# A change to a kernel

A Trainium2 kernel in raw Bass. Each change is traced through the code before it is run; then its result is given, and at the end why.

## The inputs

From the reference program:

~~~python
D_MODEL = 1024
BATCH = 1
SEQ = 128
DEPTH = 2
DEC_BATCH = 1
DEC_SEQ = 128
PAST_LEN = 128
GRID_W = 64
MIX_WIDTH = D_MODEL
HEAD_DIM = 64
ATT_WIDTH = MIX_WIDTH // 2
N_ATT_HEADS = ATT_WIDTH // HEAD_DIM
N_KV_HEADS = N_ATT_HEADS // 4
ML_WIDTH = MIX_WIDTH - ATT_WIDTH
N_ML_HEADS = 4
ML_HEAD_DIM = ML_WIDTH // N_ML_HEADS
MLSTM_CHUNK = 64
Q_BLOCK = 128
ROPE_BASE = 10000.0
N_EXPERTS = 16
N_EXPERT_GROUPS = 4
EXPERTS_PER_GROUP = N_EXPERTS // N_EXPERT_GROUPS
TOP_K = 2
D_EXPERT = 512
EPS = 1e-6
IN_WIDTHS = (ATT_WIDTH, N_KV_HEADS * HEAD_DIM, N_KV_HEADS * HEAD_DIM,
             ML_WIDTH, ML_WIDTH, ML_WIDTH, ML_WIDTH, 2 * N_ML_HEADS, 2 * N_ML_HEADS)
D_IN = sum(IN_WIDTHS)
kernel_name = 'hybrid_mlstm_gqa_grouped_moe_diffusion_step'
_drawn_inputs = setup_inputs
def setup_inputs(seed: int = 0) -> dict:
    key = jax.random.key(seed)
    ks = jax.random.split(key, 26)
    nrm = lambda k, shape, s=1.0: jax.random.normal(k, shape, jnp.float32) * s
    L = DEPTH
    return {
        'x_prompt': nrm(ks[0], (BATCH, SEQ, D_MODEL)),
        'x_sample': nrm(ks[1], (DEC_BATCH, DEC_SEQ, D_MODEL)),
        'c': nrm(ks[2], (DEC_BATCH, D_MODEL)),
        'cache_k': nrm(ks[3], (DEC_BATCH, L, PAST_LEN, N_KV_HEADS, HEAD_DIM)),
        'cache_v': nrm(ks[4], (DEC_BATCH, L, PAST_LEN, N_KV_HEADS, HEAD_DIM)),
        'state_C': nrm(ks[5], (DEC_BATCH, L, 2, N_ML_HEADS, ML_HEAD_DIM, ML_HEAD_DIM), 0.3),
        'state_n': nrm(ks[6], (DEC_BATCH, L, 2, N_ML_HEADS, ML_HEAD_DIM), 0.3),
        'state_m': nrm(ks[7], (DEC_BATCH, L, 2, N_ML_HEADS), 0.5),
        'c_ctx': nrm(ks[8], (D_MODEL,)),
        'w_mod': nrm(ks[9], (L, D_MODEL, 6 * D_MODEL), 0.5 * D_MODEL ** -0.5),
        'b_mod': nrm(ks[10], (L, 6 * D_MODEL), 0.02),
        'g_mix': 1.0 + nrm(ks[11], (L, D_MODEL), 0.1),
        'g_ffn': 1.0 + nrm(ks[12], (L, D_MODEL), 0.1),
        'w_in': nrm(ks[13], (L, D_MODEL, D_IN), D_MODEL ** -0.5),
        'b_igate': nrm(ks[14], (L, 2, N_ML_HEADS), 0.1),
        'b_fgate': jnp.linspace(3.0, 6.0, N_ML_HEADS, dtype=jnp.float32) + nrm(ks[15], (L, 2, N_ML_HEADS), 0.1),
        'g_q': 1.0 + nrm(ks[16], (L, HEAD_DIM), 0.1),
        'g_k': 1.0 + nrm(ks[17], (L, HEAD_DIM), 0.1),
        'g_mh': 1.0 + nrm(ks[18], (L, ML_WIDTH), 0.1),
        'w_out': nrm(ks[19], (L, MIX_WIDTH, D_MODEL), MIX_WIDTH ** -0.5),
        'w_router': nrm(ks[20], (D_MODEL, N_EXPERTS), D_MODEL ** -0.5),
        'b_router': nrm(ks[21], (N_EXPERTS,), 0.01),
        'w_e_gate': nrm(ks[22], (L, N_EXPERTS, D_MODEL, D_EXPERT), D_MODEL ** -0.5),
        'w_e_up': nrm(ks[23], (L, N_EXPERTS, D_MODEL, D_EXPERT), D_MODEL ** -0.5),
        'w_e_down': nrm(ks[24], (L, N_EXPERTS, D_EXPERT, D_MODEL), D_EXPERT ** -0.5),
    }
def setup_inputs(seed=0):
    import zlib
    import numpy as np
    out = dict(_drawn_inputs(seed))
    spreads = {}
    factors = {'g_q': 5.595, 'state_m': 2.681}
    for name, (base, spread) in spreads.items():
        noise = np.random.default_rng([zlib.crc32(name.encode()), seed]).standard_normal(out[name].shape)
        drawn = base * np.exp(spread * noise) if base else spread * noise
        out[name] = __import__('jax').numpy.asarray(drawn.astype(out[name].dtype))
    for name, factor in factors.items():
        out[name] = (out[name] * factor).astype(out[name].dtype)
    return out
~~~

## The kernel

This version passes the check below. Parts that the changes do not touch are left out, as marked.

~~~python
from contextlib import ExitStack
import numpy as np
import concourse.bass as bass
from concourse import mybir
F32 = mybir.dt.float32
I32 = mybir.dt.int32
BF16 = mybir.dt.bfloat16
ALU = mybir.AluOpType
ACT = mybir.ActivationFunctionType
AX_X = mybir.AxisListType.X
P = 128
D = 1024
KD = D // P
DEPTH = 2
NB = 2
# ... lines 16 to 23 left out
E = 16
GROUPS = 4
F = 512
KF = F // P
EPS = 1e-6
ROPE_BASE = 10000.0
SLOTS = 64
PAIRS = E // 2
MOD = 6 * D
MODC = MOD // P
# ... lines 34 to 37 left out
WB = 512
MOD_SLOTS = MOD // WB
ROWS_L = MODC + KD + KD + MH + 8
A_GMIX, A_GFFN, A_GMH, A_N0 = MODC, MODC + KD, MODC + 2 * KD, MODC + 2 * KD + MH
C_ID, C_KEEP, C_BEFORE, C_COS, C_SIN, C_IOTA, C_TIE, C_END = 0, 128, 384, 512, 576, 640, 640 + TOK, 656 + TOK
SPILLS = TOK // SLOTS - 1
ROW_LOADS, SMALL_LOADS, LAYER_LOADS, STATE_OUTS = 5, 10, 3, 4
SPLIT = 6
R_LOG, R_E, R_SEL, R_T, R_IN2, R_W, R_GS, R_MASK, R_G, R_POS, R_X = range(11)
def shape_constants():
# ... lines 48 to 53 left out
    half = HD // 2
# ... lines 55 to 58 left out
    out[:, C_SIN:C_SIN + HD] = np.concatenate([-np.sin(row), np.sin(row), -np.sin(col), np.sin(col)], 1)
# ... lines 60 to 65 stand in the diff
    plan = {}
    def put(key, bank, signalled=True):
        plan[key] = (bank, uses[bank], fulls[bank])
        uses[bank] += 1
        fulls[bank] += signalled
    put("cond", 7)
    for l in range(DEPTH):
# ... lines 73 to 79 stand in the diff
            put((key, l), rot[0] % 4)
# ... lines 81 to 109 left out
            turn(("C", h))
# ... lines 111 to 118 stand in the diff
        for i in range(4):
            turn(("tok", i))
        put(("router", l), 6)
        put(("pos", l), 6)
# ... lines 123 to 129 stand in the diff
            put((("y", i), l), 4 + i)
    for r in range(4):
        put(("out", r), r)
# ... lines 133 to 138 stand in the diff
    plan = {}
    def put(key):
        nonlocal n
# ... lines 142 to 155 stand in the diff
            put(("expert", l, i))
        n += RING * (PAIRS - 1)
    return plan
def build(nc, t):
    banks, weights = bank_plan(), weight_plan()
    with ExitStack() as ctx:
        def sem(name):
            return ctx.enter_context(nc.semaphore(name))
        def sb(name, shape, dt=F32, where=ctx):
            return where.enter_context(nc.sbuf_tensor(name, shape, dt))
        ps = [ctx.enter_context(nc.psum_tensor(f"ps{i}", [P, 512], F32)) for i in range(8)]
        ring = sb("ring", [P, RING, KD * WB])
        cst = sb("cst", [P, C_END])
        ones = sb("ones", [P, P])
# ... lines 170 to 176 stand in the diff
        wg = sb("wg", [P, DEPTH, KD, NG])
# ... lines 178 to 188 left out
        att = sb("att", [P, 4, 24])
# ... lines 190 to 196 stand in the diff
        count_i = sb("count_i", [P, DEPTH], I32)
        ident = cst[:, C_ID:C_ID + P]
        keep = cst[:, C_KEEP:C_KEEP + 2 * P].rearrange("p (d t) -> p d t", d=2)
        before = cst[:, C_BEFORE:C_BEFORE + P]
        with ExitStack() as mixer:
# ... lines 202 to 213 left out
            prob = sb("prob", [P, 12 * 256], where=mixer)
            pT1 = sb("pT1", [P, 4, 2, 2, P], where=mixer)
            W = sb("W", [P, 2, MH, NB, P], where=mixer)
# ... lines 217 to 222 stand in the diff
        rows = prob[0:64, 0:8 * P].rearrange("p (i b t) -> p i b t", i=4, b=NB)
        scans = prob[0:64, 8 * P:18 * P].rearrange("p (b q t) -> p b q t", b=NB, q=5)
        inter_s = pT1.ap().rearrange("p i j k t -> p (i j k t)")[:, 0:4 * (MD + 1)].rearrange("p (n d e) -> p n d e", n=2, d=2)
        with ExitStack() as experts:
            sq2 = sb("sq2", [P, KD, TOK], where=experts)
            htok = sb("htok", [P, NB, D], where=experts)
            pick = sb("pick", [P, NB, E, SLOTS], where=experts)
# ... lines 230 to 237 stand in the diff
            cmpb = sb("cmpb", [P, 8, 4, 4], where=experts)
# ... lines 239 to 243 left out
        xtok = ring[:, 5, 0:NB * D].rearrange("p (b d) -> p b d", b=NB)
        otok = sq2[:, :, :].rearrange("p k t -> p (k t)").rearrange("p (b d) -> p b d", b=NB)
        rowsin = prob[0:ROWS_L, 0:DEPTH * P].rearrange("p (l c) -> p l c", l=DEPTH)
        condr = prob[0:2 * KD, 1024:1024 + P]
        conde = prob[0:2 * KD, 1280:1280 + P]
# ... lines 249 to 255 stand in the diff
        layer_in, state_out = sem("layer_in"), sem("state_out")
# ... lines 257 to 269 left out
        y_out, kv_out, m0_clear, eps_set = sem("y_out"), sem("kv_out"), sem("m0_clear"), sem("eps_set")
        def full(eng, key):
            bank, _, n = banks[key]
            eng.wait_ge(bank_full[bank], n + 1)
            return ps[bank]
        def taken(eng, *keys):
# ... lines 276 to 281 stand in the diff
# ... lines 282 to 287 left out
            def step(ins):
                note(ins)
                settle()
# ... lines 291 to 297 left out
        def per_col(ap, width):
            return ap.unsqueeze(len(ap.shape)).broadcast_to([*ap.shape, width])
        def repeat(ap, n):
            return ap.unsqueeze(1).broadcast_to([ap.shape[0], n, *ap.shape[1:]])
        block = ctx.enter_context(nc.Block())
        @block.sync
        def _(sp):
# ... lines 305 to 308 left out
            w_up = t["w_e_up"].rearrange("l e (k p) n -> l e p k n", p=P)
# ... lines 310 to 326 stand in the diff
                    expert_read(key[1], key[2], PAIRS - 1)
                else:
                    full(sp, ((key[0], 1), key[1]))
            def load(key, src, width=WB):
                slot, _, last = weights[key]
                if last is not None:
                    was_read(last)
                elif slot == RING - 1:
# ... lines 335 to 351 stand in the diff
# ... lines 352 to 375 left out
        def _(pe):
            def begin(key):
                bank, n, _ = banks[key]
                if n > 0:
                    pe.wait_ge(bank_read[bank], n)
                return ps[bank]
            def done(key, ins):
                ins.then_inc(bank_full[banks[key][0]], 1)
            def landed(key, p=0):
                slot, n, _ = weights[key]
# ... lines 386 to 400 stand in the diff
# ... lines 401 to 404 left out
            pe.wait_ge(const_in, 16)
            pe.wait_ge(ones_set, 1)
# ... lines 407 to 416 stand in the diff
                bank = begin(("x", r))
                for k in range(4):
# ... lines 419 to 433 stand in the diff
# ... lines 434 to 463 left out
                def max_rows(d):
                    for i in range(2):
                        bank = begin((("mrow", d, i), l))
                        for j in range(2):
                            r = 32 * d + 2 * i + j
                            mm = pe.matmul(bank[:, j * TOK:(j + 1) * TOK], ident[0:64, r:r + 1].broadcast_to([64, P]),
# ... lines 470 to 484 stand in the diff
                        taken(pe, ((ready, b), l))
# ... lines 486 to 489 left out
                for b in range(NB):
                    bank = begin((("ST", b), l))
                    taken(pe, (("mkT", b), l), (("mqT", b), l))
                    for h in range(MH):
# ... lines 494 to 500 stand in the diff
# ... lines 501 to 505 left out
                    for g in range(NKV):
# ... lines 507 to 509 left out
                        for i, src in enumerate(blocks):
                            at = (g * len(blocks) + i) * P
                            for half in range(2):
# ... lines 513 to 519 stand in the diff
# ... lines 520 to 526 left out
                for par in range(2):
                    bank = begin((f"s0{par}", l))
                    for j in range(4):
# ... lines 530 to 536 stand in the diff
# ... lines 537 to 585 left out
                for h in range(MH):
                    bank = begin((("C", h), l))
                    for d in range(2):
# ... lines 589 to 595 stand in the diff
                for b in range(NB):
                    bank = begin((("mlT", b), l))
                    pe.wait_ge(ml_ready, NB * l + b + 1)
# ... lines 599 to 605 stand in the diff
# ... lines 606 to 637 left out
                def gather(p, half):
                    pe.wait_ge(bank_read[0], 2 * p + (base[0] + half))
                    for k in range(4):
                        for b in range(NB):
                            c = (4 * half + k) * P
                            mm = pe.matmul(ps[0][:, k * P:(k + 1) * P], htok[:, b, c:c + P],
# ... lines 644 to 695 stand in the diff
                gather(0, 1)
# ... lines 697 to 756 left out
            for r in range(4):
# ... lines 758 to 761 left out
                done(("out", r), mm)
# ... lines 763 to 779 stand in the diff
# ... lines 780 to 800 left out
            def normalise(l, which, ready, square):
# ... lines 802 to 805 left out
# ... lines 806 to 812 stand in the diff
                                             scale=amp[:, l % 2, which, k, b:b + 1],
                                             bias=modc[:, l % 2, 3 * KD * which + k, b:b + 1])
                ins.then_inc(h_ready, 1)
            for l in range(DEPTH):
# ... lines 817 to 921 left out
                def pick_out(p, half):
# ... lines 923 to 940 stand in the diff
# ... lines 941 to 949 left out
            for r in (0, 2):
                bank = full(act, ("out", r))
                act.activation(otok[:, r // 2, (r % 2) * 512:(r % 2 + 1) * 512], bank[:, :], ACT.Copy).then_inc(free(("out", r)), 1)
        @block.vector
        def _(dve):
# ... lines 955 to 957 left out
# ... lines 958 to 992 stand in the diff
# ... lines 993 to 1006 left out
            for l in range(DEPTH):
# ... lines 1008 to 1054 left out
                def gaps(d):
                    for i in range(2):
                        key = (("mrow", d, i), l)
                        bank = full(dve, key)
                        for j in range(2):
                            for b in range(NB):
                                h, c = 2 * i + j, j * TOK + b * P
                                ins = dve.tensor_scalar(W[:, d, h, b, :], bank[:, c:c + P], qc[:, b, 0, d * MH + h:d * MH + h + 1],
# ... lines 1063 to 1072 stand in the diff
                    ins = dve.tensor_reduce(qk_r[:, b, :], qkr[:, b, :].rearrange("p (h d) -> p h d", d=HD), AX_X, ALU.add)
                ins.then_inc(qk_ssq, 1)
                for b in range(NB):
                    key = (("mqT", b), l)
                    if b == 0:
# ... lines 1078 to 1094 left out
                        for half in range(2):
                            pieces = [a.rearrange("p h (r s i) -> p h r s i", r=2, s=2) for a in (turned, heads)]
                            sin = cst[:, C_SIN:C_SIN + HD].rearrange("p (r s i) -> p r s i", r=2, s=2)
                            ins = dve.tensor_tensor(pieces[0][:, :, :, half, :], pieces[1][:, :, :, 1 - half, :],
# ... lines 1099 to 1102 left out
                    dve.tensor_copy(mqT[:, b, :, :].rearrange("p h t -> p (h t)"), bank[:, :]).then_inc(free(key), 1)
                dve.wait_ge(decay_ready, 2 * (l + 1))
                for b in range(NB):
                    key = (("ST", b), l)
                    bank = full(dve, key)
                    for d in range(2):
# ... lines 1109 to 1118 stand in the diff
                    bank = full(dve, key)
# ... lines 1120 to 1123 left out
                def shares(i):
# ... lines 1125 to 1129 left out
                    dve.tensor_tensor(p, p, per_col(att[:, 0, 4 * i:4 * i + heads], 512 // heads), ALU.mult).then_inc(prob_ready, 1)
                peak(0)
                for i in range(6):
# ... lines 1133 to 1138 stand in the diff
                    bank = full(dve, key)
                    dve.tensor_copy(dst, bank[:, :]).then_inc(free(key), 1)
                key = ("o0", l)
                bank = full(dve, key)
                dve.tensor_copy(cat[:, 0:4, 0:P], bank[:, :].rearrange("p (k t) -> p k t", k=4)).then_inc(free(key), 1)
                dve.wait_ge(layer_in, 16 * LAYER_LOADS * (l + 1))
                dve.tensor_copy(C0[:, :, MD:MD + 1], cols[:, l, A_N0:ROWS_L].unsqueeze(2)).then_inc(c0_ready, 1)
                taken(dve, (("mo", 0), l), (("mo", 1), l))
                step(dve.tensor_scalar(og[:, :, :], og[:, :, :], 1.0, None, ALU.add))
# ... lines 1148 to 1163 left out
                for h in range(MH):
                    key = (("num", 0, h), l)
                    bank = full(dve, key)
                    dve.tensor_copy(num[:, 0, h, :, :].rearrange("p d e -> p (d e)"), bank[:, 0:2 * (MD + 1)]).then_inc(free(key), 1)
                for h in range(MH):
# ... lines 1169 to 1171 left out
                    dve.tensor_tensor(num[:, 1, h, :, :].rearrange("p d e -> p (d e)"), bank[:, 0:2 * (MD + 1)],
# ... lines 1173 to 1178 stand in the diff
                dve.tensor_copy(ncol[:, :], Cn[:, :, MD]).then_inc(n_ready, 1)
# ... lines 1180 to 1183 left out
                dve.tensor_copy(nst[:, :], bank[0:8, 0:P]).then_inc(free(key), 1)
                key = (("mlT", 1), l)
                bank = full(dve, key)
                for h in range(MH):
                    ins = dve.tensor_scalar(cat[:, MH + h, P:2 * P], bank[:, h * P:(h + 1) * P],
# ... lines 1189 to 1196 stand in the diff
                    return rt[:, i, lo:hi]
# ... lines 1198 to 1239 left out
                for b in range(NB):
                    ins = dve.tensor_tensor(pick[:, b, :, :], repeat(cst[:, C_IOTA:C_IOTA + SLOTS], E),
                                            per_col(r(R_POS, b * E, (b + 1) * E), SLOTS), ALU.is_equal)
                ins.then_inc(pick_ready, 1)
                for i in (1, 3):
                    key = (("scat", i), l)
                    bank = full(dve, key)
# ... lines 1247 to 1267 stand in the diff
                    n = SPILLS * e + c + 1
                    dve.wait_ge(spill_turn[l], n)
                    for b in range(NB):
                        one = rt[:, R_POS, bass.ds(e + b * E, 1)].broadcast_to([P, SLOTS])
                        ins = dve.tensor_tensor(spick[:, b, :], cst[:, bass.ds(c * SLOTS + (C_IOTA + SLOTS), SLOTS)], one,
# ... lines 1273 to 1373 left out
~~~

## The check

Each version is built for the chip and then run in the instruction-level simulator with its race detector on. The run must end, and the outputs must be finite and agree with the reference within bounds. A version can fail by a data race, a semaphore race, a deadlock, NaN or inf, wrong values, a read of memory that it has not written, or a refusal by the build. The simulator fills memory that was never written with NaN and refuses most reads of bytes that still belong to an earlier tile. The race detector takes semaphore waits and drains, with what follows from them, as order. Queue order serves between TensorE's matmuls and transposes, except in the row-tile case below; on another engine it does not order a compute instruction's write after an earlier compute instruction's read, whatever the distance. It also counts as data races, when nothing orders them, two engines on one PSUM bank and 32-partition quadrant, reads included; two matmuls from different row tiles of one tiling mode into one bank and quadrant; and two Pool instructions in which different Q7 cores both read or both write the same 16 partitions, the cores being counted from each operand's start partition. A wait on an engine's compute instruction covers its earlier compute instructions. Most reads of SBUF or PSUM bytes last written under another tensor's name are refused, padding included.

## Change 1, to the kernel above

~~~diff
--- before.py
+++ after.py
@@ -60,6 +60,9 @@
     out[:, C_IOTA:C_IOTA + TOK] = np.arange(TOK)[None, :]
     out[:, C_TIE:C_TIE + 16] = (np.arange(4)[None, :] < np.arange(4)[:, None]).reshape(1, 16)
     return out
+def later_modulation(l):
+    own = [(l, i) for i in range(4, MOD_SLOTS)]
+    return own + [(l + 1, i) for i in range(4)] if l + 1 < DEPTH else own
 def bank_plan():
     uses = [0] * 8
     fulls = [0] * 8
@@ -73,7 +76,8 @@
         put(("rows", l), 6)
     for r in range(4):
         put(("x", r), r)
-    put(("mod", 0), 7, signalled=False)
+    put(("mod", 0, 0), 7, signalled=False)
+    put(("modT", 0, 0), 7)
     for l in range(DEPTH):
         rot = [0]
         def turn(key):
@@ -111,8 +115,10 @@
         turn("nT")
         for b in range(NB):
             turn(("mlT", b))
-        if l + 1 < DEPTH:
-            put(("mod", l + 1), 7, signalled=False)
+        for ll, i in later_modulation(l):
+            if i % 4 == 0:
+                put(("mod", ll, i // 4), 7, signalled=False)
+                put(("modT", ll, i // 4), 7)
         for i in range(4):
             turn(("mix", i))
         put(("ssq2", l), 6)
@@ -123,7 +129,7 @@
         for i in range(4):
             put((("scat", i), l), 4 + i)
         plan["moe", l], plan["moe_full", l] = list(uses), list(fulls)
-        for bank, n in enumerate((2 * PAIRS, 2 * PAIRS, PAIRS, PAIRS)):
+        for bank, n in enumerate((2 * PAIRS, 2 * PAIRS, 2 * PAIRS, PAIRS)):
             uses[bank] += n
             fulls[bank] += n
         for i in range(4):
@@ -133,6 +139,12 @@
     return plan
 PROJ = {"mk": (1280, 512), "mq": (768, 512), "mv": (1792, 512), "aq": (0, 512), "akv": (512, 256),
         "mo": (2304, 512)}
+def stream(l):
+    rest = [("mod", *block) for block in later_modulation(l)]
+    keys = []
+    for g in PROJ:
+        keys += [(g, l), rest.pop(0)]
+    return keys + rest
 def weight_plan():
     n = 0
     last = [None] * RING
@@ -142,14 +154,11 @@
         plan[key] = (n % RING, n // RING, last[n % RING])
         last[n % RING] = key
         n += 1
-    for i in range(MOD_SLOTS):
+    for i in range(4):
         put(("mod", 0, i))
     for l in range(DEPTH):
-        for g in PROJ:
-            put((g, l))
-        if l + 1 < DEPTH:
-            for i in range(MOD_SLOTS):
-                put(("mod", l + 1, i))
+        for key in stream(l):
+            put(key)
         for i in range(2):
             put(("out", l, i))
         for i in range(RING):
@@ -170,7 +179,7 @@
         eps = sb("eps", [P, 1])
         xT = sb("xT", [P, KD, TOK])
         hT = sb("hT", [P, KD, TOK])
-        cT = sb("cT", [P, 2 * KD])
+        cT = sb("cT", [P, KD, 32])
         cols = sb("cols", [P, DEPTH, ROWS_L])
         modc = sb("modc", [P, 2, MODC, NB])
         amp = sb("amp", [P, 2, 2, KD, NB])
@@ -190,7 +199,6 @@
         dn = sb("dn", [P, NB, MH, 2])
         hr = sb("hr", [P, NB, MH])
         ncol = sb("ncol", [P, 8])
-        nst = sb("nst", [8, P])
         mnew = sb("mnew", [64, DEPTH])
         gpad = sb("gpad", [P, 2, NB, 64])
         zeros = sb("zeros", [P, P], BF16)
@@ -217,6 +225,8 @@
         sq = work[:, 0:KD * TOK].rearrange("p (k t) -> p k t", k=KD)
         num = work[:, :].rearrange("p (b h d e) -> p b h d e", b=NB, h=MH, d=2)
         cat = hT
+        mrow = prob[:, 18 * P:18 * P + WB]
+        nst = prob[0:8, 22 * P:23 * P]
         kw = mq[:, :, :].rearrange("p d (h e) -> p d h e", h=MH)
         Cn = qk[:, :, :].rearrange("p b n -> p (b n)")[:, 0:8 * (MD + 1)].rearrange("p (g e) -> p g e", g=8)
         pT0 = mkT[:, :, :, :]
@@ -230,8 +240,9 @@
             gpick = sb("gpick", [P, NB, E, SLOTS], where=experts)
             scat = sb("scat", [P, PAIRS, TOK], where=experts)
             xe = sb("xe", [P, KD, P], where=experts)
-            ex = sb("ex", [P, 2, KF, SLOTS], where=experts)
-            hid = sb("hid", [P, 2, KF, SLOTS], where=experts)
+            ex = sb("ex", [P, F], where=experts)
+            hid = sb("hid", [P, F], where=experts)
+            hidT = sb("hidT", [P, KF, P], where=experts)
             ye = sb("ye", [P, D], where=experts)
             rt = sb("rt", [P, 16, 32], where=experts)
             cmpa = sb("cmpa", [P, 8, 4, 4], where=experts)
@@ -249,7 +260,7 @@
         bank_full = [sem(f"bank_full{i}") for i in range(8)]
         bank_read = [sem(f"bank_read{i}") for i in range(8)]
         slot_landed = [sem(f"slot_landed{i}") for i in range(RING)]
-        mod_read, gate_read, down_read = sem("mod_read"), sem("gate_read"), sem("down_read")
+        mod_read, mod_rows = sem("mod_read"), sem("mod_rows")
         dve_step, act_step = sem("dve_step"), sem("act_step")
         const_in, x_in, cond_in, rows_in, small_in = (sem(n) for n in (
             "const_in", "x_in", "cond_in", "rows_in", "small_in"))
@@ -276,6 +287,8 @@
             for key in keys:
                 bank, n, _ = banks[key]
                 eng.wait_ge(bank_read[bank], n + 1)
+        def mod_order(l, i):
+            return MOD_SLOTS * l + i + 1
         def free(key):
             return bank_read[banks[key][0]]
         def stepper(eng, done_steps):
@@ -310,17 +323,15 @@
             w_down = t["w_e_down"].rearrange("l e (k p) n -> l e p k n", p=P)
             def expert_read(l, i, p):
                 base = banks["moe_full", l]
-                if i in (0, 2):
-                    sp.wait_ge(gate_read, 2 * p + (E * l + i // 2 + 1))
-                elif i in (1, 3):
-                    sp.wait_ge(bank_full[1], 2 * p + (base[1] + i // 2 + 1))
-                elif i == 4:
-                    sp.wait_ge(down_read, p + (PAIRS * l + 1))
+                if i < 2:
+                    sp.wait_ge(bank_full[1], 2 * p + (base[1] + 1))
+                elif i < 4:
+                    sp.wait_ge(bank_full[2], 2 * p + (base[2] + 1))
                 else:
-                    sp.wait_ge(bank_full[3], p + (base[3] + 1))
+                    sp.wait_ge(bank_full[2], 2 * p + (base[2] + 2))
             def was_read(key):
                 if key[0] == "mod":
-                    sp.wait_ge(mod_read, MOD_SLOTS * key[1] + key[2] + 1)
+                    sp.wait_ge(mod_read, mod_order(key[1], key[2]))
                 elif key[0] == "out":
                     full(sp, (("mix", 2 * key[2] + 1), key[1]))
                 elif key[0] == "expert":
@@ -335,17 +346,22 @@
                     taken(sp, ("x", 0), ("x", 1), ("x", 2), ("x", 3))
                 dst = ring[:, slot, 0:KD * width].rearrange("p (k n) -> p k n", k=KD)
                 sp.dma_start(dst, src).then_inc(slot_landed[slot], 16)
-            for i in range(MOD_SLOTS):
+            sp.dma_start(condr[0:KD, :], t["c_ctx"].rearrange("(k c) -> k c", k=KD)).then_inc(cond_in, 16)
+            sp.dma_start(condr[KD:2 * KD, :], t["c"].rearrange("a (k c) -> (a k) c", k=KD)).then_inc(cond_in, 16)
+            sp.dma_start(cst[:, :], t["constants"]).then_inc(const_in, 16)
+            for i in range(4):
                 load(("mod", 0, i), w_mod[0, :, :, i * WB:(i + 1) * WB])
             for l in range(DEPTH):
-                for g, (c0, width) in PROJ.items():
-                    load((g, l), w_in[l, :, :, c0:c0 + width], width)
-                if l + 1 < DEPTH:
-                    for i in range(MOD_SLOTS):
-                        load(("mod", l + 1, i), w_mod[l + 1, :, :, i * WB:(i + 1) * WB])
+                for key in stream(l):
+                    if key[0] == "mod":
+                        _, ll, i = key
+                        load(key, w_mod[ll, :, :, i * WB:(i + 1) * WB])
+                    else:
+                        c0, width = PROJ[key[0]]
+                        load(key, w_in[l, :, :, c0:c0 + width], width)
                 for i in range(2):
                     load(("out", l, i), w_out[l, :, :, i * WB:(i + 1) * WB])
-                blocks = ((w_gate, 0, KD), (w_up, 0, KD), (w_gate, 1, KD), (w_up, 1, KD), (w_down, 0, KF), (w_down, 1, KF))
+                blocks = ((w_gate, 0, KD), (w_gate, 1, KD), (w_up, 0, KD), (w_up, 1, KD), (w_down, 0, KF), (w_down, 1, KF))
                 def pair_loads(p):
                     for i, (w, j, k) in enumerate(blocks):
                         slot, _, last = weights["expert", l, i]
@@ -386,15 +402,19 @@
                 pe.wait_ge(slot_landed[slot], p * 16 + 16 * (n + 1))
                 return ring[:, slot, :]
             def modulation(l, i):
-                if i == 0:
-                    begin(("mod", l))
+                if i % 4 == 0:
+                    begin(("mod", l, i // 4))
                 w = landed(("mod", l, i)).rearrange("p (k n) -> p k n", k=KD)
-                for j in range(4):
-                    c = 2 * (4 * i + j)
-                    for k in range(KD):
-                        mm = pe.matmul(ps[7][:, c:c + 2], w[:, k, j * P:(j + 1) * P], cT[:, k:2 * KD:KD],
-                                       start=(k == 0), stop=(k == KD - 1))
+                for k in range(KD):
+                    for c in range(4):
+                        mm = pe.matmul(ps[7][32 * c:32 * c + 32, (i % 4) * P:(i % 4 + 1) * P], cT[:, k, :],
+                                       w[:, k, c * P:(c + 1) * P], start=(k == 0), stop=(k == KD - 1))
                 mm.then_inc(mod_read, 1)
+            def modulation_turned(l, g):
+                bank = begin(("modT", l, g))
+                for i in range(4):
+                    mm = pe.transpose(bank[:, i * P:(i + 1) * P], mrow[:, i * P:(i + 1) * P], ident)
+                done(("modT", l, g), mm)
             def norm_sums(key, square, n):
                 bank = begin(key)
                 pe.wait_ge(square_a, n)
@@ -407,10 +427,9 @@
             bank = begin("cond")
             pe.wait_ge(cond_silu, 1)
             done("cond", pe.transpose(bank[:, 0:2 * KD], condr, ident[0:2 * KD, 0:2 * KD]))
-            pe.wait_ge(rows_in, 16 * ROW_LOADS * DEPTH)
-            for l in range(DEPTH):
-                bank = begin(("rows", l))
-                done(("rows", l), pe.transpose(bank[:, 0:ROWS_L], rowsin[:, l, :], ident[0:ROWS_L, 0:ROWS_L]))
+            taken(pe, "cond")
+            for i in range(2):
+                modulation(0, i)
             pe.wait_ge(x_in, 16 * NB)
             for r in range(4):
                 b, half = r // 2, r % 2
@@ -419,15 +438,20 @@
                     c = (4 * half + k) * P
                     mm = pe.transpose(bank[:, k * P:(k + 1) * P], xtok[:, b, c:c + P], ident)
                 done(("x", r), mm)
-            taken(pe, "cond")
-            for i in range(MOD_SLOTS):
+            pe.wait_ge(rows_in, 16 * ROW_LOADS * DEPTH)
+            for l in range(DEPTH):
+                bank = begin(("rows", l))
+                done(("rows", l), pe.transpose(bank[:, 0:ROWS_L], rowsin[:, l, :], ident[0:ROWS_L, 0:ROWS_L]))
+            for i in range(2, 4):
                 modulation(0, i)
             for l in range(DEPTH):
-                turns = iter(range(MOD_SLOTS if l + 1 < DEPTH else 0))
+                turns = iter(later_modulation(l))
                 def next_modulation(count):
-                    for _, i in zip(range(count), turns):
-                        modulation(l + 1, i)
+                    for _, (ll, i) in zip(range(count), turns):
+                        modulation(ll, i)
                 norm_sums(("ssq1", l), sq, 2 * l + 1)
+                if l == 0:
+                    modulation_turned(0, 0)
                 pe.wait_ge(h_ready, 2 * (2 * l + 1))
                 pe.wait_ge(small_in, 16 * SMALL_LOADS)
                 bank = begin(("gates", l))
@@ -470,15 +494,22 @@
                                            scans[:, :, 0, :], start=True, stop=True)
                         done((("mrow", d, i), l), mm)
                 project("mk")
+                next_modulation(1)
                 gate_rows()
                 project("mq")
+                next_modulation(1)
                 project("mv")
+                next_modulation(1)
                 project("aq")
+                next_modulation(1)
                 scan_columns()
                 max_rows(0)
                 project("akv")
+                modulation_turned(l, 1)
+                next_modulation(1)
                 max_rows(1)
                 project("mo")
+                next_modulation(1)
                 for b in range(NB):
                     for key, src, ready in (("mkT", mk, "mk"), ("mqT", mq, "mq")):
                         bank = begin(((key, b), l))
@@ -494,7 +525,7 @@
                         mm = pe.matmul(bank[:, h * P:(h + 1) * P], mkT[:, b, h, :], mqT[:, b, h, :],
                                        start=True, stop=True)
                     done((("ST", b), l), mm)
-                next_modulation(2)
+                next_modulation(1)
                 pe.wait_ge(layer_in, 16 * LAYER_LOADS * (l + 1))
                 for b in (1, 0):
                     bank = begin((f"qT{b}", l))
@@ -513,7 +544,7 @@
                                 mm = pe.matmul(bank[64 * half:64 * half + 64, at:at + P], src, ident,
                                                start=True, stop=True)
                     done((f"kT{b}", l), mm)
-                next_modulation(1)
+                modulation_turned(l, 2)
                 taken(pe, ("qT1", l), ("kT1", l))
                 for i in range(4):
                     bank = begin((f"s1{i}", l))
@@ -530,7 +561,7 @@
                         mm = pe.matmul(bank[:, j * P:(j + 1) * P], qT[64 * par:64 * par + 64, 0, j, :],
                                        kT0[64 * par:64 * par + 64, j // 2, :], start=True, stop=True)
                     done((f"s0{par}", l), mm)
-                next_modulation(1)
+                next_modulation(2)
                 for i in range(4):
                     bank = begin((f"p1{i}", l))
                     pe.wait_ge(prob_ready, 6 * l + i + 1)
@@ -589,7 +620,8 @@
                         mm = pe.matmul(bank[:, d * (MD + 1):(d + 1) * (MD + 1)], kw[:, d, h, :], mv[:, 0, h, :],
                                        start=True, stop=True)
                     done((("C", h), l), mm)
-                next_modulation(2)
+                if l + 1 < DEPTH:
+                    modulation_turned(l + 1, 0)
                 bank = begin(("nT", l))
                 pe.wait_ge(n_ready, l + 1)
                 done(("nT", l), pe.transpose(bank[0:8, 0:P], ncol[:, :], ident))
@@ -599,7 +631,6 @@
                     for h in range(MH):
                         mm = pe.transpose(bank[:, h * P:(h + 1) * P], og[:, b, h * MD:(h + 1) * MD], ident)
                     done((("mlT", b), l), mm)
-                    next_modulation(1 if b == 0 else MOD_SLOTS)
                 taken(pe, ("o1", l), ("o0", l), (("mlT", 0), l), (("mlT", 1), l))
                 for s in range(2):
                     w = landed(("out", l, s)).rearrange("p (k n) -> p k n", k=KD)
@@ -644,52 +675,51 @@
                                            pick[:, b, bass.ds(2 * p, 2), :].rearrange("p e c -> p (e c)"),
                                            start=(b == 0), stop=(b == NB - 1))
                     mm.then_inc(bank_full[0], 1)
-                def gate_up(p, j):
-                    if j == 0:
-                        pe.wait_ge(bank_read[0], 2 * p + (base[0] + 2))
-                    pe.wait_ge(bank_read[1], 2 * p + (base[1] + j))
+                def gate_up(p):
+                    pe.wait_ge(bank_read[0], 2 * p + (base[0] + 2))
                     for u in range(2):
-                        w = landed(("expert", l, 2 * j + u), p).rearrange("p (k n) -> p k n", k=KD)
-                        for f in range(KF):
-                            c = (u * KF + f) * SLOTS
-                            for k in range(KD):
-                                mm = pe.matmul(ps[1][:, c:c + SLOTS], w[:, k, f * P:(f + 1) * P],
-                                               xe[:, k, j * SLOTS:(j + 1) * SLOTS],
-                                               start=(k == 0), stop=(k == KD - 1))
-                        mm.then_inc((gate_read, bank_full[1])[u], 1)
-                def down(p, j):
-                    w = landed(("expert", l, 4 + j), p).rearrange("p (k n) -> p k n", k=KF)
-                    pe.wait_ge(bank_read[1], 2 * p + (base[1] + j + 1))
-                    if j == 0:
-                        pe.wait_ge(bank_read[2], p + base[2])
-                        pe.wait_ge(bank_read[3], p + base[3])
+                        pe.wait_ge(bank_read[1 + u], 2 * p + base[1 + u])
+                        w = [landed(("expert", l, 2 * u + j), p).rearrange("p (k n) -> p k n", k=KD) for j in range(2)]
+                        for k in range(KD):
+                            for j in range(2):
+                                mm = pe.matmul(ps[1 + u][64 * j:64 * j + 64, :], xe[:, k, j * SLOTS:(j + 1) * SLOTS],
+                                               w[j][:, k, :], start=(k == 0), stop=(k == KD - 1))
+                        mm.then_inc(bank_full[1 + u], 1)
+                def hidden_turned(p):
+                    pe.wait_ge(bank_read[3], p + base[3])
+                    pe.wait_ge(bank_read[2], 2 * p + (base[2] + 1))
+                    for f in range(KF):
+                        mm = pe.transpose(ps[3][:, f * P:(f + 1) * P], hid[:, f * P:(f + 1) * P], ident)
+                    mm.then_inc(bank_full[3], 1)
+                def down(p):
+                    pe.wait_ge(bank_read[3], p + (base[3] + 1))
+                    pe.wait_ge(bank_read[1], 2 * p + (base[1] + 1))
+                    w = [landed(("expert", l, 4 + j), p).rearrange("p (k n) -> p k n", k=KF) for j in range(2)]
                     for half in range(2):
                         for k in range(KF):
-                            mm = pe.matmul(ps[2 + half][64 * j:64 * j + 64, :], hid[:, j, k, :],
-                                           w[:, k, half * 512:(half + 1) * 512], start=(k == 0), stop=(k == KF - 1))
-                        if j == 1:
-                            mm.then_inc(bank_full[2 + half], 1)
-                        elif half == 1:
-                            mm.then_inc(down_read, 1)
+                            for j in range(2):
+                                mm = pe.matmul(ps[1 + half][64 * j:64 * j + 64, :], hidT[:, k, j * SLOTS:(j + 1) * SLOTS],
+                                               w[j][:, k, half * 512:(half + 1) * 512],
+                                               start=(k == 0), stop=(k == KF - 1))
+                        mm.then_inc(bank_full[1 + half], 1)
                 def scatter(p):
-                    pe.wait_ge(bank_read[2], p + (base[2] + 1))
-                    pe.wait_ge(bank_read[3], p + (base[3] + 1))
+                    pe.wait_ge(bank_read[1], 2 * p + (base[1] + 2))
+                    pe.wait_ge(bank_read[2], 2 * p + (base[2] + 2))
                     for dj in range(KD):
                         mm = pe.matmul(ps[4 + dj // 2][:, (dj % 2) * TOK:(dj % 2 + 1) * TOK], ye[:, dj * P:(dj + 1) * P],
                                        scat[:, bass.ds(p, 1), :].rearrange("p a t -> p (a t)"),
                                        start=False, stop=False, skip_group_check=True)
                     return mm
                 def pair(p, first=False, last=False):
-                    gate_up(p, 0)
+                    gate_up(p)
+                    if not last:
+                        gather(p + 1, 0)
                     if not first:
                         scatter(p - 1)
-                    gate_up(p, 1)
-                    if not last:
-                        gather(p + 1, 0)
-                    down(p, 0)
+                    hidden_turned(p)
                     if not last:
                         gather(p + 1, 1)
-                    down(p, 1)
+                    down(p)
                 pe.wait_ge(pick_ready, l + 1)
                 taken(pe, *[(("tok", i), l) for i in range(4)])
                 gather(0, 0)
@@ -763,17 +793,14 @@
         @block.scalar
         def _(act):
             note, settle, step = stepper(act, act_step)
-            act.dma_start(condr[0:KD, :], t["c_ctx"].rearrange("(k c) -> k c", k=KD)).then_inc(cond_in, 16)
-            act.dma_start(condr[KD:2 * KD, :], t["c"].rearrange("a (k c) -> (a k) c", k=KD)).then_inc(cond_in, 16)
-            act.dma_start(cst[:, :], t["constants"]).then_inc(const_in, 16)
+            for b, name in enumerate(("x_prompt", "x_sample")):
+                act.dma_start(xtok[:, b, :], t[name][0]).then_inc(x_in, 16)
             for l in range(DEPTH):
                 act.dma_start(rowsin[0:MODC, l, :], t["b_mod"][l].rearrange("(k c) -> k c", c=P)).then_inc(rows_in, 16)
                 act.dma_start(rowsin[A_GMIX:A_GFFN, l, :], t["g_mix"][l].rearrange("(k c) -> k c", c=P)).then_inc(rows_in, 16)
                 act.dma_start(rowsin[A_GFFN:A_GMH, l, :], t["g_ffn"][l].rearrange("(k c) -> k c", c=P)).then_inc(rows_in, 16)
                 act.dma_start(rowsin[A_GMH:A_N0, l, :], t["g_mh"][l].rearrange("(k c) -> k c", c=P)).then_inc(rows_in, 16)
                 act.dma_start(rowsin[A_N0:ROWS_L, l, :], t["state_n"][0, l].rearrange("a h c -> (a h) c")).then_inc(rows_in, 16)
-            for b, name in enumerate(("x_prompt", "x_sample")):
-                act.dma_start(xtok[:, b, :], t[name][0]).then_inc(x_in, 16)
             for l in range(DEPTH):
                 act.dma_start(wg[:, l, :, :], t["w_in"][l].rearrange("(k p) n -> p k n", p=P)[:, :, GATE0:GATE0 + NG])\
                    .then_inc(small_in, 16)
@@ -806,7 +833,7 @@
                 step(act.activation(rstd[:, :], bank[:, 0:TOK], ACT.Ln, scale=1.0 / D, bias=eps[:, :]))
                 act.activation(rstd[:, :], rstd[:, :], ACT.Exp, scale=-0.5).then_inc(free(key), 1)
                 act.wait_ge(normed_g, 2 * l + which + 1)
-                act.wait_ge(mod_ready, l + 1)
+                act.wait_ge(mod_ready, 3 * l + (1, 3)[which])
                 for k in range(SPLIT, KD):
                     for b in range(NB):
                         ins = act.activation(hT[:, k, b * P:(b + 1) * P], square[:, k, b * P:(b + 1) * P], ACT.Identity,
@@ -923,18 +950,17 @@
                     act.wait_ge(bank_full[0], 2 * p + (base[0] + half + 1))
                     act.activation(xe[:, 4 * half:4 * half + 4, :], ps[0][:, :].rearrange("p (k c) -> p k c", k=4),
                                    ACT.Copy).then_inc(bank_read[0], 1)
-                def silu(p, j):
-                    act.wait_ge(bank_full[1], 2 * p + (base[1] + j + 1))
-                    act.activation(ex[:, j, :, :], ps[1][:, 0:KF * SLOTS].rearrange("p (f c) -> p f c", f=KF), ACT.Exp,
-                                   scale=-1.0).then_inc(silu_exp, 1)
                 def pair(p, last=False):
-                    silu(p, 0)
-                    silu(p, 1)
+                    act.wait_ge(bank_full[1], 2 * p + (base[1] + 1))
+                    act.activation(ex[:, :], ps[1][:, :], ACT.Exp, scale=-1.0).then_inc(silu_exp, 1)
                     if not last:
                         pick_out(p + 1, 0)
+                    act.wait_ge(bank_full[3], p + (base[3] + 1))
+                    act.activation(hidT[:, :, :].rearrange("p k c -> p (k c)"), ps[3][:, :], ACT.Copy).then_inc(bank_read[3], 1)
+                    if not last:
                         pick_out(p + 1, 1)
-                    act.wait_ge(bank_full[2], p + (base[2] + 1))
-                    act.activation(ye[:, 0:512], ps[2][:, :], ACT.Copy).then_inc(bank_read[2], 1)
+                    act.wait_ge(bank_full[1], 2 * p + (base[1] + 2))
+                    act.activation(ye[:, 0:512], ps[1][:, :], ACT.Copy).then_inc(bank_read[1], 1)
                 pick_out(0, 0)
                 pick_out(0, 1)
                 for i in (0, 2):
@@ -958,35 +984,41 @@
             dve.memset(eps[:, :], EPS).then_inc(eps_set, 1)
             dve.memset(m0[:, :, :], 0.0).then_inc(m0_clear, 1)
             dve.memset(gpad[:, :, :, :], 0.0)
+            dve.memset(cT[:, :, :], 0.0)
             dve.wait_ge(cond_exp, 1)
             step(dve.tensor_scalar(conde, conde, 1.0, None, ALU.add))
             step(dve.reciprocal(conde, conde))
             dve.tensor_tensor(condr, condr, conde, ALU.mult).then_inc(cond_silu, 1)
             bank = full(dve, "cond")
-            dve.tensor_copy(cT[:, :], bank[:, 0:2 * KD]).then_inc(free("cond"), 1)
+            dve.tensor_copy(cT[:, :, 0:NB], bank[:, 0:2 * KD].rearrange("p (b k) -> p k b", b=NB)).then_inc(free("cond"), 1)
             for l in range(DEPTH):
                 bank = full(dve, ("rows", l))
                 dve.tensor_copy(cols[:, l, :], bank[:, 0:ROWS_L]).then_inc(free(("rows", l)), 1)
             taken(dve, ("rows", DEPTH - 1))
-            def modulation_columns(l):
-                dve.wait_ge(mod_read, MOD_SLOTS * (l + 1))
-                key = ("mod", l)
-                dve.tensor_tensor(modc[:, l % 2, :, :], ps[7][:, 0:2 * MODC].rearrange("p (m b) -> p m b", b=NB),
-                                  per_col(cols[:, l, 0:MODC], NB), ALU.add).then_inc(free(key), 1)
-                taken(dve, key)
-                for which, g in enumerate((A_GMIX, A_GFFN)):
-                    c = (3 * which + 1) * KD
-                    ins = dve.scalar_tensor_tensor(amp[:, l % 2, which, :, :], modc[:, l % 2, c:c + KD, :], 1.0,
-                                                   per_col(cols[:, l, g:g + KD], NB), ALU.add, ALU.mult)
-                ins.then_inc(mod_ready, 1)
+            def modulation_rows(l, g):
+                dve.wait_ge(mod_read, mod_order(l, 4 * g + 3))
+                dve.tensor_copy(mrow[:, :], ps[7][:, :]).then_inc(free(("mod", l, g)), 1)
+            def modulation_columns(l, g):
+                key = ("modT", l, g)
+                bank = full(dve, key)
+                part = modc[:, l % 2, 2 * KD * g:2 * KD * (g + 1), :]
+                step(dve.tensor_tensor(part, bank[:, :].rearrange("p (m x) -> p m x", x=32)[:, :, 0:NB],
+                                       per_col(cols[:, l, 2 * KD * g:2 * KD * (g + 1)], NB), ALU.add))
+                if g != 1:
+                    which, scale, weight = (0, part[:, KD:, :], A_GMIX) if g == 0 else (1, part[:, :KD, :], A_GFFN)
+                    step(dve.scalar_tensor_tensor(amp[:, l % 2, which, :, :], scale, 1.0,
+                                                  per_col(cols[:, l, weight:weight + KD], NB), ALU.add, ALU.mult))
+                dve.engine_nop().then_inc(mod_ready, 1)
             def normalise(l, which, ready, square):
                 taken(dve, *ready)
+                if l == 0 and which == 0:
+                    modulation_rows(0, 0)
                 dve.tensor_tensor(square[:, 4:8, :], xT[:, 4:8, :], xT[:, 4:8, :], ALU.mult).then_inc(square_v, 1)
                 taken(dve, (f"ssq{which + 1}", l))
                 step(dve.tensor_tensor(square[:, 0:SPLIT, :], xT[:, 0:SPLIT, :], repeat(rstd[:, :], SPLIT), ALU.mult))
                 if l == 0 and which == 0:
-                    modulation_columns(0)
-                dve.wait_ge(mod_ready, l + 1)
+                    modulation_columns(0, 0)
+                dve.wait_ge(mod_ready, 3 * l + (1, 3)[which])
                 for k in range(SPLIT):
                     for b in range(NB):
                         ins = dve.tensor_scalar(hT[:, k, b * P:(b + 1) * P], square[:, k, b * P:(b + 1) * P],
@@ -1063,10 +1095,12 @@
                                                         0.0, ALU.subtract, ALU.max)
                         ins.then_inc(free(key), 1)
                 gaps(0)
+                modulation_rows(l, 1)
                 for b in range(NB):
                     key = (("akv", b), l)
                     bank = full(dve, key)
                     dve.tensor_copy(qk[:, b, NQ * HD:], bank[:, 0:2 * NKV * HD]).then_inc(free(key), 1)
+                modulation_columns(l, 1)
                 gaps(1)
                 for b in range(NB):
                     dve.wait_ge(qk_sq, NB * l + b + 1)
@@ -1109,10 +1143,12 @@
                         ins = dve.tensor_tensor(W[:, d, :, b, :], bank[:, :].rearrange("p (h t) -> p h t", h=MH),
                                                 W[:, d, :, b, :], ALU.mult)
                     ins.then_inc(free(key), 1)
+                modulation_rows(l, 2)
                 for key, dst in ((("kT1", l), kT1[:, :, :].rearrange("p g t -> p (g t)")),
                                  (("kT0", l), kT0[:, :, :].rearrange("p g t -> p (g t)"))):
                     bank = full(dve, key)
                     dve.tensor_copy(dst, bank[:, 0:dst.shape[1]]).then_inc(free(key), 1)
+                modulation_columns(l, 2)
                 def peak(i):
                     key = (f"s1{i}", l) if i < 4 else (f"s0{i - 4}", l)
                     heads = 2 if i < 4 else 4
@@ -1133,6 +1169,8 @@
                     if i < 5:
                         peak(i + 1)
                     shares(i)
+                if l + 1 < DEPTH:
+                    modulation_rows(l + 1, 0)
                 for key, dst in ((("p11", l), pT1[:, 1, :, :, :].rearrange("p j k t -> p (j k t)")),
                                  (("p13", l), pT1[:, 3, :, :, :].rearrange("p j k t -> p (j k t)")),
                                  (("p01", l), pT0[:, 1, :, :].rearrange("p j t -> p (j t)"))):
@@ -1173,6 +1211,8 @@
                                       inter_s[:, h % 2, :, :].rearrange("p d e -> p (d e)"), ALU.add).then_inc(free(key), 1)
                 taken(dve, (("num", 0, MH - 1), l))
                 heads_out(0)
+                if l + 1 < DEPTH:
+                    modulation_columns(l + 1, 0)
                 taken(dve, (("num", 1, MH - 1), l))
                 heads_out(1)
                 taken(dve, (("C", MH - 1), l))
@@ -1189,8 +1229,6 @@
                                             cols[:, l, A_GMH + h:A_GMH + h + 1], None, ALU.mult)
                 ins.then_inc(free(key), 1)
                 residual(l, "mix", 2)
-                if l + 1 < DEPTH:
-                    modulation_columns(l + 1)
                 dve.wait_ge(state_out, 16 * STATE_OUTS * (l + 1))
                 normalise(l, 1, [(("mix", 3), l)], sq2)
                 def r(i, lo=0, hi=2 * E):
@@ -1247,21 +1285,18 @@
                     dve.tensor_copy(scat[:, 2 * i:2 * i + 2, :].rearrange("p a t -> p (a t)"), bank[:, :]).then_inc(free(key), 1)
                 base = banks["moe_full", l]
                 def pair(p):
-                    for j in range(2):
-                        n = 3 * (2 * PAIRS * l + j)
-                        e = ex[:, j, :, :]
-                        gate = ps[1][:, 0:KF * SLOTS].rearrange("p (f c) -> p f c", f=KF)
-                        up = ps[1][:, KF * SLOTS:].rearrange("p (f c) -> p f c", f=KF)
-                        dve.wait_ge(silu_exp, 2 * p + (2 * PAIRS * l + j + 1))
-                        dve.tensor_scalar(e, e, 1.0, None, ALU.add).then_inc(silu_step, 1)
-                        dve.wait_ge(silu_step, 6 * p + (n + 1))
-                        dve.reciprocal(e, e).then_inc(silu_step, 1)
-                        dve.wait_ge(silu_step, 6 * p + (n + 2))
-                        dve.tensor_tensor(e, gate, e, ALU.mult).then_inc(silu_step, 1)
-                        dve.wait_ge(silu_step, 6 * p + (n + 3))
-                        dve.tensor_tensor(hid[:, j, :, :], up, e, ALU.mult).then_inc(bank_read[1], 1)
-                    dve.wait_ge(bank_full[3], p + (base[3] + 1))
-                    dve.tensor_copy(ye[:, 512:1024], ps[3][:, :]).then_inc(bank_read[3], 1)
+                    n = 2 * PAIRS * l
+                    dve.wait_ge(silu_exp, p + (PAIRS * l + 1))
+                    dve.tensor_scalar(ex[:, :], ex[:, :], 1.0, None, ALU.add).then_inc(silu_step, 1)
+                    dve.wait_ge(silu_step, 2 * p + (n + 1))
+                    dve.reciprocal(ex[:, :], ex[:, :]).then_inc(silu_step, 1)
+                    dve.wait_ge(silu_step, 2 * p + (n + 2))
+                    dve.tensor_tensor(ex[:, :], ps[1][:, :], ex[:, :], ALU.mult).then_inc(bank_read[1], 1)
+                    dve.wait_ge(bank_read[1], 2 * p + (banks["moe", l][1] + 1))
+                    dve.wait_ge(bank_full[2], 2 * p + (base[2] + 1))
+                    dve.tensor_tensor(hid[:, :], ps[2][:, :], ex[:, :], ALU.mult).then_inc(bank_read[2], 1)
+                    dve.wait_ge(bank_full[2], 2 * p + (base[2] + 2))
+                    dve.tensor_copy(ye[:, 512:1024], ps[2][:, :]).then_inc(bank_read[2], 1)
                 with dve.Fori(0, PAIRS) as p:
                     pair(p)
                 def spill(e, c):
~~~

### Trace

1. Hunks in order.
- `later_modulation`, `bank_plan`: bank 7 gets `("mod",l,g)` (unsignalled) and `("modT",l,g)` (signalled) for g = 0..2. Bank 2 gets 2*PAIRS in the expert phase.
- `stream`, `weight_plan`: mod blocks interleave with the projections in the ring.
- Buffers: `cT` [P,8,32]. `mrow` = `prob[:, 2304:2816]`, `nst` = `prob[0:8, 2816:2944]`. `ex` and `hid` are [P,512]; `hidT` is new.
- Semaphores: `gate_read` and `down_read` are replaced by bank counts. `mod_rows` is unused.
- SP: cond and constants loads move here, and the load order follows `stream`.
- PE: modulation in four column tiles, then transposed; calls are redistributed. The expert path puts tokens on partitions.
- ACT: `xtok` loads come first, `mod_ready` thresholds change, the expert pair is rewritten.
- DVE: memset of `cT`, `modulation_rows`, `modulation_columns`, their placements, the expert pair.

2. Modulation indices. Block i, column group c goes to partitions 32c..32c+31 and columns (i%4)*128 onwards. Transposing block i puts it at column i*128+32c+x, so m = 4i+c with x in 0..31, matching `rearrange("p (m x) -> p m x", x=32)[:, :, 0:NB]`. Group g covers m 16g..16g+15, which is `2*KD*g`. g=0 holds shift and scale 1, g=1 holds gate 1 and shift 2, g=2 holds scale 2 and gate 2. The `part[:, KD:]` and `part[:, :KD]` choices agree. Does interleaving c inside k break the groups? The Trainium skill's PSUM page gives the zero region as bank × written quadrant; the four tiles use four quadrants, and a later i starts only when the earlier sums are complete. Values hold.

3. `cT`. The memset and the later `tensor_copy` are both DVE. Between them stand two `step(...)` instructions, whose waits cover earlier DVE work, and the cond copy follows a PE transpose gated by `cond_silu`. Ordered. Columns 2..31 are zero, so the unused rows are finite.

4. `mod_ready`. Increments come as (0,0)=1, (0,1)=2, (0,2)=3, (1,0)=4, (1,1)=5, (1,2)=6. Thresholds `3*l + (1, 3)[which]` are 1, 3, 4, 6. They match. The `engine_nop` follows stepped instructions.

5. Ring. mod(0,0..3) take slots 0..3, mk slot 4, mod(0,4) slot 5. `xtok` sits in slot 5, and its first load there waits `taken(sp, ("x", 0), ...)`. PE reads x before needing mod(0,4). The order mk, mod, mq, mod, ... equals the PE order. Closes.

6. Count of PE modulations in layer 0. The projections consume i=4..9 and the call after ST consumes i=10 if no call is left out before it. `modulation_turned(l, 2)` needs i=11, since DVE's `modulation_rows(l,2)` waits `mod_read` 12. Is i=11 missing, giving a deadlock? Old lines 486 to 489 are left out; the transposes and `done` need about three of those four lines, so a filler call may be there. The reduction from 2 to 1 also fits one hidden call making exactly eight. Lines left out decide this; no finding is taken.

7. Group (1,0) then needs four blocks: `next_modulation(2)` after the s0 scores and two more in left-out lines, before `modulation_turned(l + 1, 0)`. DVE's side is printed: after `shares(5)` comes `modulation_rows(l + 1, 0)`, which waits `mod_read` 16 and then writes `mrow`, before the p11, p13 and p01 copies.

8. `mrow` overlaps `prob[:, 2304:2816]`. `prob` is 12*256 = 3072 columns, six blocks of 512, one per `shares(i)`. Block 4 is 2048..2559 and block 5 is 2560..3071. So `mrow` covers the second half of block 4 and the first half of block 5, the s0 probabilities of both parities. Uses for (l,1) come before any probability is written. For (l,2) the transposes precede the s0 matmuls on PE, and the exponentials wait for those full counts. Both close.

9. For (1,0) the write follows `shares(5)`, and PE still has to transpose blocks 4 and 5 into p00 and p01. What orders DVE's write after those reads? `modulation_rows` has only `dve.wait_ge(mod_read, mod_order(l, 4 * g + 3))`, value 16. No `full` of p00 or p01 stands before it; p01 is awaited only afterwards. The order would exist only if modulation (1,3) is issued on PE after p01.

10. Can it be issued after p01? If the probability transposes turn over banks 0..3 like the other `turn` keys, p10..p13 fill all four and the next ones reuse the banks of p10 and p11. p11 is freed by DVE after `modulation_rows(1,0)`. With (1,3) behind such a reuse, DVE waits for PE and PE for DVE, a deadlock. With (1,3) ahead, as fillers between the score and probability stages suggest, `mod_read` reaches 16 while p00 and p01 are unread. DVE then writes 2304..2815, and nothing orders that write after PE's read of block 4 for p00. The bank lines are left out, so a separate bank for p0 could save it.

11. Expert phase. Bank 1 per pair: gate full 2p+1, read by the DVE multiply; down full 2p+2, read by ACT. Bank 2: up 2p+1, read by the hid multiply; down 2p+2, read into `ye[:, 512:1024]`. Bank 3: one each. PE waits `2*p + base[1 + u]`; at p=0 that is base, at p=3 base+6, at p=7 base+14. Plan totals of 16, 16, 16, 8 agree.

12. Reuse in the expert phase. The `ex` rewrite at p+1 follows gate(p+1), behind `hidden_turned(p)`, which waited the hid read. `hid` at p+1 follows up(p+1), behind the transposes. `hidT` at p+1 follows `bank_full[3]`, issued after down(p). `ye` at p is written after down(p), itself after scatter(p-1). `xe` is overwritten after gather(p+1,0), issued after gate_up(p). Ring reuse waits gate on bank 1 at 2p+1, up on bank 2 at 2p+1, down on bank 2 at 2p+2. Column tiles at 0 and 64 use separate quadrants. All close.

13. `nst` in `prob` at 2816 is written after the nT transpose, far behind the probability reads. Spill code is left out, so its use of changed buffers is unseen.

14. Weighing. The expert path and modulation indexing hold. The fault met first is step 9: `mrow` for layer 1 group 0 overwrites attention probabilities that PE has yet to transpose, guarded only by `mod_read`. A data race is the forecast; a deadlock is the alternative if the hidden modulation calls lie later.

Verdict before the run: it fails with a data race (chance of passing: 36 in 100).

### Result

The version deadlocked.

~~~text
DeadlockException: Deadlock detected!
simulate(): machine quiescent with 29 timeline(s) still parked — deadlock:
  core 0 I-3353: parked on SemWait { wait: SyncWait { sync_type: semaphore, id: 105, ant_name: Some("bank_full5"), wait_mode: sem_ge_imm, wait_value: Some(1), wait_reg: None }, receive_overhead_ns: 8 }
  core 0 I-3867: parked on SemWait { wait: SyncWait { sync_type: semaphore, id: 141, ant_name: Some("log1p"), wait_mode: sem_ge_imm, wait_value: Some(1), wait_reg: None }, receive_overhead_ns: 7 }
[cut]
~~~

## Trying a fix

The message shows waits for `bank_full5` to reach 1 and `log1p` to reach 1; it names neither engine, and the rest is cut. Bank 7 explains an early stall. Its first uses are `cond`, `("mod", 0, 0)` and `("modT", 0, 0)`, so `begin(("mod", 0, 1))` needs `bank_read[7]` at 3. Only the `cond` copy and `modulation_rows(0, 0)` increment it: 2. The change's `modulation_columns` reads `modT` under `step` and never uses `free(key)`. PE therefore stops at the first `next_modulation(1)` after `project("mk")`, before `gate_rows()`; the two printed waits are likely downstream. A repair can count every `modT` read. The shared helper is the place, since it mends all groups and layers; `taken(dve, key)` then gives the order that `step` gave.

~~~diff
--- before.py
+++ after.py
@@ -1003,6 +1003,7 @@
                 bank = full(dve, key)
                 part = modc[:, l % 2, 2 * KD * g:2 * KD * (g + 1), :]
-                step(dve.tensor_tensor(part, bank[:, :].rearrange("p (m x) -> p m x", x=32)[:, :, 0:NB],
-                                       per_col(cols[:, l, 2 * KD * g:2 * KD * (g + 1)], NB), ALU.add))
+                dve.tensor_tensor(part, bank[:, :].rearrange("p (m x) -> p m x", x=32)[:, :, 0:NB],
+                                  per_col(cols[:, l, 2 * KD * g:2 * KD * (g + 1)], NB), ALU.add).then_inc(free(key), 1)
+                taken(dve, key)
                 if g != 1:
                     which, scale, weight = (0, part[:, KD:, :], A_GMIX) if g == 0 else (1, part[:, :KD, :], A_GFFN)
~~~

Each `modT` read now raises `bank_read[7]`, so `("mod", 0, 1)` finds its 3 and later uses match the plan. `taken` completes the write of `modc` before `amp` or the nop. The stall came before attention, so it may hide step 9's race on `mrow`, or a deadlock if block (1, 3) comes late. The left-out modulation calls decide that, which keeps the chance below even. Chance of passing: 37 in 100.

The patched version failed with a data race.

~~~text
RaceCondition: Single-core race (core 0)
WRITE(prob) without proper synchronization with prior op WRITE(prob) which is DVE instruction #125, but this WRITE is only synchronized with DVE instructions through #124.
Prior Instruction I-4017 : DVE TensorTensor wait:S[dve_step]>=33 out=[dt.float32@prob_set+2560:[[3072, 128], [1, 512]]] in=[dt.float32@prob_set+2560:[[3072, 128], [1, 512]], dt.float32@att_set+20:[[96, 128], [1, 4], [0, 128]]] op=AluOpType.mult  update:S[prob_ready]++1
Current Instruction I-4019 : DVE TensorCopy wait:S[mod_read]>=16 out=[dt.float32@prob_set+2304:[[3072, 128], [1, 512]]] in=[dt.float32@ps7_set:[[512, 128], [1, 512]]]  update:S[bank_read7]++1
~~~

### A second try, on top of the first

The first deadlock is gone: the run now passes the `modT` waits and reaches the point of step 9. The current instruction is the `mrow` copy, waiting `mod_read` at 16, which is `mod_order(1, 3)`; it writes `prob` columns 2304 to 2815. The prior one is the multiply of `shares(5)`, writing 2560 to 3071. Both are DVE, and nothing between them waits for `prob_ready`, so 2560 to 2815 are written twice unordered. The change put `modulation_rows(l + 1, 0)` there. A wait on DVE's own multiply would not put the copy behind PE's transposes of both s0 blocks. A place after DVE's wait for `o0` covers both: `o0` likely follows the p00 and p01 transposes, which follow all shares. `modulation_rows(l, 1)` and `(l, 2)` precede that layer's probabilities, so they stay.

~~~diff
--- before.py
+++ after.py
@@ -1171,6 +1171,4 @@
                         peak(i + 1)
                     shares(i)
-                if l + 1 < DEPTH:
-                    modulation_rows(l + 1, 0)
                 for key, dst in ((("p11", l), pT1[:, 1, :, :, :].rearrange("p j k t -> p (j k t)")),
                                  (("p13", l), pT1[:, 3, :, :, :].rearrange("p j k t -> p (j k t)")),
@@ -1181,4 +1179,6 @@
                 bank = full(dve, key)
                 dve.tensor_copy(cat[:, 0:4, 0:P], bank[:, :].rearrange("p (k t) -> p k t", k=4)).then_inc(free(key), 1)
+                if l + 1 < DEPTH:
+                    modulation_rows(l + 1, 0)
                 dve.wait_ge(layer_in, 16 * LAYER_LOADS * (l + 1))
                 dve.tensor_copy(C0[:, :, MD:MD + 1], cols[:, l, A_N0:ROWS_L].unsqueeze(2)).then_inc(c0_ready, 1)
~~~

The wait for `o0` orders the `mrow` copy after the shares and likely after every probability transpose. PE needs this copy only at `modulation_turned(l + 1, 0)`, behind the `C` products, and DVE has by then released the p11, p13, p01 and `o0` banks, so a new cycle is unlikely. The left-out end of attention and the left-out spill code, neither yet proven by a run, remain the main risk. Chance of passing: 70 in 100.

The patched version passed the check.

The runs bear out both faults, the missing `modT` release and the unordered writes of `prob`; the patched version was not run on a chip. The patch cures both faults. PE's reads of the probabilities were never reported as a race; that `o0` follows them rests on left-out lines. The `mrow` copy gives up its overlap with those transposes and `o0`; straight after the p11, p13, p01 loop would likely do too.

## Why change 1 failed

The deciding rule comes from the code's own counts: each `put` on a bank raises `uses`, and `begin` waits for that many increments of `bank_read`. Before the change, `modulation_columns` released `("mod", l)` with `free(key)` itself. `mod_ready` is another semaphore and releases no bank. A chip would hang too: the Trainium skill's page on debugging hangs names unsatisfiable semaphore waits as a cause (not run).

The second fault has its own rule: queue order on DVE did not serve between two writes of the same bytes; the detector asked for a wait that covers the earlier write. The wait on `mod_read` speaks of the modulation matmuls; it covers neither `shares(5)` nor any read of the probabilities that PE makes after block (1, 3). Before the change `modulation_columns(l + 1)` stood after `residual(l, "mix", 2)` and wrote only `modc` and `amp`, so nothing of it touched `prob`.

The trace in hindsight. Step 4 fell short. Its order of increments and its thresholds agree as planned, but it closed on `engine_nop` and assumed that every group of modulation could be issued. No step counted `bank_read[7]`, although step 1 listed bank 7's new uses. Quoting `begin`, with `pe.wait_ge(bank_read[bank], n)`, beside the DVE read `step(dve.tensor_tensor(part, bank[:, :]...` would have shown the missing release.

Steps 6 and 7 counted later modulation calls, yet the first call after `project("mk")` already blocks. Step 14 was wrong to name step 9 as the fault met first, and the verdict of a data race followed from it.

Steps 8 and 9 had the right place and the right semaphore: the run after the first try raced there. It named a pair that step 9 did not ask about, though: DVE's multiply in `shares(5)` against DVE's own copy into `mrow`. PE's reads, which step 9 feared, were not reported; the one printed race does not show that they were ordered in that version. The deadlock of step 10 at that place did not come. The patched version waits for `("o0", l)` before the copy, and o0, by its name, is computed from the transposes of the probabilities; the lines that compute it are left out.

To carry over. When a change adds planned uses of a PSUM bank whose waits are computed from a use count, match each planned use that a later waiting use counts to one increment of that bank's read semaphore; an increment of another semaphore after the read does not release the bank.
